# Hybrid convolution and attention block with a squared-ReLU MLP

A Trainium2 kernel in Tile, and a series of changes to it. Each change is traced through the code, then its result is given.

The kernel projects the normalised input through `w_in`, runs attention, a short convolution and gates, mixes them, and ends with a two-layer MLP and a final scaling into `out`. Large products go through `Group` and `Unit`, which replace a two-by-two block product by seven products such as A11, S2 and A22. `Pipe.step` overlaps them: in one step a new product is split into F32R high and low parts, the product of two steps before is evicted from PSUM, and the previous one issues its matmuls. Attention runs as `Visit` objects popped in such steps, and small jobs are deferred by `pipe.fill`. Pools with tags and fixed `bufs` hold the tiles, DRAM tiles carry intermediate results between phases, and the waits that Tile derives from tile accesses order the engines.

## The inputs

The reference program's inputs, by name, type and shape:

~~~text
x: float32 [1, 512, 2048]
g_mix: float32 [1, 2048]
w_in: float32 [1, 2048, 10248]
b_f: float32 [1, 8]
b_gate: float32 [1, 4096]
conv_w: float32 [1, 3, 1024]
w_conv_out: float32 [1, 1024, 2048]
w_attn_out: float32 [1, 1024, 2048]
w_mix_out: float32 [1, 2048, 2048]
g_mlp: float32 [1, 2048]
w_ff1: float32 [1, 2048, 8192]
w_ff2: float32 [1, 8192, 2048]
g_final: float32 [2048]
~~~

## The kernel

This version passes the check below. Parts that the changes do not touch are left out, as marked.

~~~python
from contextlib import ExitStack
import concourse.bass as bass
import concourse.tile as tile
from concourse import mybir
from concourse._compat import with_exitstack
from concourse.masks import make_identity
F32 = mybir.dt.float32
F32R = mybir.dt.float32r
BF16 = mybir.dt.bfloat16
AF = mybir.ActivationFunctionType
ALU = mybir.AluOpType
AX = mybir.AxisListType
P = 128
S = 512
D = 2048
KT = D // P
NT = S // P
HS = S // 2
CW = D // 2
CT = CW // P
AW = D // 2
NH = AW // P
DFF = 4 * D
EPS = 1e-6
NEG = -1.0e30
COL_K, COL_Q = 3 * CW + AW, 3 * CW
COL_AV = 3 * CW + 2 * AW
COL_F = COL_AV + AW
COL_GC = COL_F + NH
COL_GA = COL_GC + D
VW = AW // 4
V1W = (AW // 2 + NH) // 2
QSCALE = float(P) ** -0.5
WBUF, SHIFT, PAD = 33 * 64, 16, 16
ORDER = ("A11", "A12", "S4", "S2", "S3", "S1", "A22")
SUMS = ((1, 2), (3, 4))
LATER = 3
PLACE = {"A11": 0, "A12": 1, "S4": 2, "S2": 3, "S1": 4, "S3": 5, "A22": 6}
@with_exitstack
def tile_hybrid_block(ctx: ExitStack, tc, x, g_mix, w_in, b_f, b_gate, conv_w, w_conv_out,
                      w_attn_out, w_mix_out, g_mlp, w_ff1, w_ff2, g_final, out):
    nc = tc.nc
    x, out = x[0], out[0]
    w_in, w_conv_out, w_attn_out, w_mix_out = w_in[0], w_conv_out[0], w_attn_out[0], w_mix_out[0]
    w_ff1, w_ff2 = w_ff1[0], w_ff2[0]
    const = ctx.enter_context(tc.tile_pool(name="const", bufs=1))
    stat = ctx.enter_context(tc.tile_pool(name="stat", bufs=2))
    main = ctx.enter_context(tc.tile_pool(name="main", bufs=1))
    pp = ExitStack()
    psum = pp.enter_context(tc.tile_pool(name="psum", bufs=1, space=bass.MemoryType.PSUM, reuse_waits="tile"))
    dram = ctx.enter_context(tc.tile_pool(name="dram", bufs=1, space=bass.MemoryType.DRAM))
    def phase(name):
        return tc.tile_pool(name=name, bufs=1, reuse_waits="tile")
    def bank(i, name):
        return psum.tile([P, S], F32, tag=f"p{i}", name=name)
    def pair(i, dt, name):
        return main.tile([P, 2, D], dt, tag=f"t{i}", name=name)
    def otile(shape, name, dt=F32):
        return main.tile(shape, dt, tag="o", name=name, bufs=5)
    v_d = dram.tile([NT, P, AW], F32, name="v_d")
    kq_d = dram.tile([2, NH, P, S], F32, name="kq_d")
    z_d = dram.tile([3, CT, P, S], F32, name="z_d")
    g_d = dram.tile([2, KT, P, S], F32, name="g_d")
    y_d = dram.tile([CT, P, S], F32, name="y_d")
    a_d = dram.tile([CT, P, S], F32, name="a_d")
    x1_d = dram.tile([NT, P, D], F32, name="x1_d")
    s_d = [dram.tile([P, 2, 4, 7, HS], F32, name=f"s_d{i}") for i in range(DFF // 1024)]
    warm = const.tile([P, 1], F32, name="warm")
    nc.vector.memset(warm, 0.0)
    nc.scalar.activation(out=warm, in_=warm, func=AF.Square)
    ident = const.tile([P, P], F32, name="ident")
    make_identity(nc, ident)
    mhalf = const.tile([P, 1], F32, name="mhalf")
    nc.gpsimd.memset(mhalf, -0.5)
    NV = 4 * KT + 3 * CT
    cols = const.tile([P, NV], F32, name="cols")
    bf = const.tile([P, NH], F32, name="bf")
    fl = const.tile([P, NT, NH], F32, name="fl")
    gmixT, gmlpT = cols[:, 0:KT], cols[:, KT:2 * KT]
    bgT = cols[:, 2 * KT:4 * KT]
    cwT = cols[:, 4 * KT:]
    def split(src, hi, lo):
        nc.scalar.activation(out=hi, in_=src, func=AF.Copy)
        nc.vector.tensor_tensor(out=lo, in0=src, in1=hi.bitcast(F32), op=ALU.subtract)
    def sub(out, a, b):
        nc.vector.tensor_tensor(out=out, in0=a, in1=b, op=ALU.subtract)
    def add(out, a, b):
        nc.vector.tensor_tensor(out=out, in0=a, in1=b, op=ALU.add)
    def parts(shape, at=0):
        q, w = shape[1:]
        return tuple(main.tile([P, WBUF], F32R, tag=tag, name=tag, bufs=2)[:, at:at + q * w]
                     .rearrange("p (q c) -> p q c", q=q) for tag in ("th", "tl"))
    otile([P, 2, V1W], "lay")
    for i in range(4):
        main.tile([P, KT // 2, V1W], F32, tag=f"x{i}", name="lay")
    main.tile([P, PAD], F32, tag="pad", name="lay")
# ... lines 97 to 99 left out
    for i in range(8):
        bank(i, "lay")
    def mm_cols(ps, Sx, hi, lo, first, extra=None, late=0):
        ps = ps[0].rearrange("p (j s) -> p j s", j=2)
        nq = hi.shape[1]
        for qs in (range(nq - late), range(nq - late, nq)):
            for part, q in [(part, q) for part in range(2) for q in qs]:
# ... lines 107 to 112 left out
                for j in range(2):
# ... lines 114 to 118 left out
                    else:
                        nc.tensor.matmul(o, lo[:, q, js], Sh, start=False, stop=q == nq - 1, skip_group_check=True)
    def mm_rows(ps, Sx, hi, lo, first):
        nq, w = hi.shape[1], hi.shape[2]
        nb = Sx(0)[0].shape[-1] // P
        outs = [ps[b][:, :w] if len(ps) == nb else ps[0][:, b * w:(b + 1) * w] for b in range(nb)]
        blocks = [slice(b * P, (b + 1) * P) for b in range(nb)]
        for part in range(2):
            for q in range(nq):
                Sh, Sl = Sx(q)
                if part == 0:
                    for b, (o, ts) in enumerate(zip(outs, blocks)):
                        begin = first and q == 0 and (b == 0 or len(ps) == nb)
                        nc.tensor.matmul(o, Sh[:, ts], hi[:, q, :], start=begin, stop=False, skip_group_check=True)
                    for o, ts in zip(outs, blocks):
                        nc.tensor.matmul(o, Sl[:, ts], hi[:, q, :], start=False, stop=False, skip_group_check=True)
                else:
                    for o, ts in zip(outs, blocks):
                        nc.tensor.matmul(o, Sh[:, ts], lo[:, q, :], start=False, stop=q == nq - 1,
                                         skip_group_check=True)
    def mm_blocks(ps, Sx, hi, lo, first):
        for b, o in enumerate(ps):
            ts = slice(b * P, (b + 1) * P)
            mm_rows((o,), lambda q: tuple(e[:, ts] for e in Sx(q)), hi, lo, first)
    def moving(t):
        return lambda q: (t[:, 0, q, :], t[:, 1, q, :])
    free = [0, 1, 2, 3]
    class Pipe:
        def __init__(self):
            self.cur = self.last = self.old = None
            self.todo, self.n, self.visits = {}, 0, []
        def fill(self, wait, work):
            self.todo.setdefault(self.n + wait, []).append(work)
        def drain(self):
            for n in sorted(self.todo):
                for work in self.todo.pop(n):
                    work()
        def step(self, p=None, sub=None, after=None, early=None, guest=False):
            last, cur, old = self.last, self.cur, self.old
            self.last, self.old = cur, last
            if early:
                last.evict()
                early(p)
            visit = self.visits.pop(0) if guest and self.visits else None
            if visit:
                p.high()
                visit.first()
            if sub:
                sub()
            if p:
                p.split()
            if visit:
                visit.second()
            if after:
                after()
            if last and not early:
                last.evict()
            if old:
                old.finish()
            for work in self.todo.pop(self.n, ()):
                work()
            if cur:
                cur.go()
            self.cur = p
            self.n += 1
        def end(self):
            while self.cur or self.last or self.old:
                self.step()
    pipe = Pipe()
    class Product:
        def __init__(self, mm, ps, first, move, src, shape, shift, extra=None):
            self.mm, self.ps, self.first, self.move, self.src = mm, ps, first, move, src
            self.shape, self.shift, self.more = shape, shift, extra if isinstance(extra, tuple) else (extra,) if extra else ()
            self.hi, self.evict, self.finish = None, lambda: None, lambda: None
        def high(self):
            self.hi, self.lo = parts(self.shape, self.shift)
            nc.scalar.activation(out=self.hi, in_=self.src, func=AF.Copy)
# ... lines 196 to 199 left out
        def go(self):
            self.mm(self.ps(), self.move, self.hi, self.lo, self.first, *self.more)
    class Group:
        order = ((0, 0), (1, 0), (1, 1), (0, 1))
        def __init__(self, view, c1, c2, w, ST, mm, banks, put, scale=1.0, extra={}):
            self.extra = extra
            self.view, self.cs, self.w, self.ST, self.mm, self.banks = view, (c1, c2), w, ST, mm, banks
            self.put, self.scale, self.at, self.X, self.A = put, scale, {}, {}, {}
        def load(self, i, j):
            t = main.tile([P, KT // 2, self.w], F32, tag=f"x{free[0]}", name=f"x{i}{j}")
# ... lines 210 to 220 left out
        def product(self, n, ij, which, first):
            return Product(self.mm, self.acc(which), first, self.ST(n), self.X[ij], [P, KT // 2, self.w],
                           SHIFT if self.w == HS else 0, self.extra.get(n))
        def snap(self, which, scale=1.0):
            s, ps = otile([P, 2, self.w], "o"), self.A[which]
            if len(ps) == 1:
# ... lines 227 to 231 left out
            return s
        def plus(self, s, which, scale=1.0):
            ps = self.A[which]
            if len(ps) == 1:
# ... lines 236 to 243 left out
        def done(self, *ij):
            free.append(self.at.pop(ij))
            self.X.pop(ij)
        def begin(self, keep=False, late=False):
            r = self.r = {}
            for ij in ((0, 0), (1, 0)):
                if ij not in self.at:
                    self.load(*ij)
            p = self.product("A11", (0, 0), "a", True)
            def evict():
                r["s1"] = self.snap("a")
            p.evict = evict
            pipe.step(p, guest=True)
            p = self.product("A12", (1, 0), "b", True)
            p.evict = lambda: self.plus(r["s1"], "b")
            p.finish = lambda: self.put(0, 0, r["s1"])
            if keep and not late:
                for ij in ((1, 1), (0, 1)):
                    if ij not in self.at:
                        self.load(*ij)
                self.turns = self.turned()
            else:
                self.turns = None
            pipe.step(p, after=next(self.turns) if self.turns else None)
            if not keep:
                self.done(0, 0)
                self.done(1, 0)
        def turned(self, two=False):
            x00, x01, x10, x11 = (self.X[ij] for ij in ((0, 0), (0, 1), (1, 0), (1, 1)))
            def both():
                sub(x01, x11, x01)
                add(x00, x00, x01)
# ... lines 276 to 290 left out
            def fetch():
                if ahead:
                    ahead.load(*ahead.order[len(ahead.at)])
            def s3():
                r["d1"] = self.snap("d", self.scale)
            def s2():
                r["s2"] = self.snap("a")
# ... lines 298 to 301 left out
            def put1():
                self.put(1, 1, r["d1"])
                self.put(0, 1, r["s4"])
# ... lines 305 to 335 left out
    def manual():
        E = mybir.EngineType
        return tc.manual_schedule(engines={E.PE, E.DVE, E.Activation, E.Pool, E.SP})
    def eights(t, w=S):
        return tuple(t[:, e].rearrange("p (k s) -> p k s", s=w) for e in range(2))
    def wchunk(view, k0, c0, slot):
        raw = main.tile([P, 4, S], F32, tag=f"x{slot}", name="raw")
# ... lines 343 to 347 left out
    def slot(slots):
        turns[0] += 1
        return slots[turns[0] % len(slots)]
    def gemm_t(view, kt, c0, act, banks, consume, slots=(0, 3, 2)):
# ... lines 352 to 360 left out
        for j in range(4):
            consume(j, ps[j])
    def mm3(ps, xh, xl, hi, lo, first, last):
        nc.tensor.matmul(ps, xh, hi, start=first, stop=False)
        nc.tensor.matmul(ps, xh, lo, start=False, stop=False)
        nc.tensor.matmul(ps, xl, hi, start=False, stop=last)
    def gemm_n(view, kt, c0, act, banks, consume, toks=range(NT), slots=(0, 3, 2), between={}):
        ps = {t: bank(i, "pn") for t, i in zip(toks, banks)}
        for k0 in range(0, kt, 4):
            hi, lo = wchunk(view, k0, c0, slot(slots))
            for q in range(4):
                k = k0 + q
                A = {t: act(k, t) for t in toks}
# ... lines 374 to 379 left out
    def rstd_of(part):
        n = part.shape[1] if len(part.shape) == 3 else 1
        v, r = (stat.tile([P, 2], F32, tag=name, name=name)[:, :n] for name in ("v", "r"))
# ... lines 383 to 385 left out
    def square_part(src, part, junk):
        nc.scalar.activation(out=junk, in_=src, func=AF.Square, scale=D ** -0.5, accum_out=part)
    class Quarters:
        def __init__(self, ph, gT):
# ... lines 390 to 394 left out
            self.h2 = self.quad(ph.tile([P, 2, D], F32, tag="h", name="h2"))
            self.H = {(0, 0): self.h1[:, 1], (1, 0): self.h1[:, 0], (0, 1): self.h2[:, 1], (1, 1): self.h2[:, 0]}
        def moving(self, n):
            return moving(self.ST[n])
        def quad(self, t):
            return t.rearrange("p e (q s) -> p e q s", q=KT // 2)
        def tiles(self, n):
            self.ST[n] = self.quad(pair(PLACE[n], F32R, n))
        def put(self, n, src, ts=slice(0, HS)):
            split(src[:, :, ts], self.ST[n][:, 0, :, ts], self.ST[n][:, 1, :, ts])
        def block(self, xt, part, t):
            r = rstd_of(part)
            i, ts = t // 2, slice(t % 2 * P, (t % 2 + 1) * P)
            dg = const.tile([P, P], F32, tag="dg", name="dg", bufs=2)
# ... lines 409 to 424 left out
        def sums(self):
            H = self.H
# ... lines 427 to 437 left out
    for t in range(NT):
# ... lines 439 to 443 left out
        if t == 0:
            rows = main.tile([NV, P], F32, tag="x3", name="rows")
# ... lines 446 to 454 left out
    ss1 = const.tile([P, NT, 5], F32, name="ss1")
# ... lines 456 to 458 left out
    def squares(t):
        for i in range(4):
            square_part(xin[t][:, i * S:(i + 1) * S], ss1[:, t, i:i + 1], junk[:, i * S:(i + 1) * S])
# ... lines 462 to 469 left out
    def store_v(c0, w):
        def put(i, j, v):
            c = c0 + j * w
            n = min(w, AW - c)
            nc.gpsimd.dma_start(out=v_d[2 * i:2 * i + 2, :, c:c + n].rearrange("t p c -> p t c"), in_=v[:, :, :n])
            if n < w:
                add(fl[:, 2 * i:2 * i + 2, :], v[:, :, n:], bf.unsqueeze(1).to_broadcast([P, 2, NH]))
        return put
    def store_kq(hp):
        def put(i, j, v):
            nc.gpsimd.dma_start(out=kq_d[j, 2 * hp:2 * hp + 2, :, i * HS:(i + 1) * HS].rearrange("b p c -> p b c"), in_=v)
        return put
    cV = COL_AV + AW // 2
    gV1 = Group(w_in, cV, cV + V1W, V1W, Q1.moving, mm_rows, ((0, 1), (2, 3), (6, 7), (4, 5)), store_v(AW // 2, V1W))
    gV0 = Group(w_in, COL_AV, COL_AV + VW, VW, Q1.moving, mm_rows, ((4,), (3,), (6,), (7,)), store_v(0, VW))
    def kq(hp, banks):
        return Group(w_in, COL_K + hp * HS, COL_Q + hp * HS, HS, Q1.moving, mm_cols, banks, store_kq(hp), QSCALE,
                     extra={"S3": "first"})
    def steady(n):
        return ((2 + n % 2,), (3 - n % 2,), (0,), (1,))
    heads = [gV0] + [kq(hp, ((a,), (3,), (3 + hp % 2 * 3,), (7,))) for hp, a in enumerate((0, 1, 2, 5))]
    for g in heads:
        g.begin()
        g.order = ((1, 1), (0, 1), (0, 0), (1, 0))
    pipe.end()
    Q1.sums()
    ph.close()
    ph = ExitStack()
    pb = ph.enter_context(phase("pb"))
    def at(name, tag, shape=None, dt=F32):
        return pb.tile(shape or [P, S], dt, tag=tag, name=name, bufs=1 + (tag == "vv"))
    TAGS = ("kT", "qT", "vv", "p", "pt", "vv")
    for tag in TAGS:
        at("lay", tag, [P, S + 2])
    ut = at("ut", "p")
    nc.gpsimd.memset(ut, 1.0)
    nc.gpsimd.affine_select(out=ut[:, :P], in_=ut[:, :P], compare_op=ALU.is_ge, fill=0.0, base=0,
                            pattern=[[1, P]], channel_multiplier=-1)
    identb = const.tile([P, P], BF16, name="identb")
    nc.vector.tensor_copy(identb, ident)
    maskb = const.tile([P, P], BF16, name="maskb")
    nc.gpsimd.memset(maskb, 0.0)
    nc.gpsimd.affine_select(out=maskb, in_=maskb, compare_op=ALU.is_ge, fill=NEG, base=0,
                            pattern=[[-1, P]], channel_multiplier=1)
    cparts = pb.tile([96, S], BF16, name="cparts")
    nc.gpsimd.memset(cparts, 0.0)
    sel = pb.tile([96, NH, P], BF16, name="sel")
# ... lines 517 to 520 left out
    fa, lf = const.tile([P, NT, NH], F32, name="fa"), const.tile([P, NT, NH], F32, name="lf")
    cn = const.tile([P, NT, NH], F32, name="cn")
    def log_forget():
        nc.scalar.activation(out=fa, in_=fl, func=AF.Abs)
        nc.scalar.activation(out=fa, in_=fa, func=AF.Exp, scale=-1.0)
# ... lines 526 to 528 left out
    class Visit:
        def __init__(self, first, second=lambda: None):
            self.first, self.second = first, second
    made = {}
    def summed():
        pc = bank(4, "pc")
        for t in range(NT):
            nc.tensor.matmul(pc[:NH, t * P:], lf[:, t, :], ut[:, :S - t * P], start=(t == 0), stop=(t == NT - 1))
        ncT = made["ncT"] = at("ncT", "pt", [NH, S])
        nc.vector.tensor_scalar(out=ncT, in0=pc[:NH, :], scalar1=-1.0, scalar2=None, op0=ALU.mult)
    def parted():
        ncT, pcn = made["ncT"], bank(5, "pcn")
        for t in range(NT):
            nc.tensor.transpose(pcn[:, t * NH:(t + 1) * NH], ncT[:, t * P:(t + 1) * P], ident[:NH, :NH])
        c1, c1b = at("c1", "p", [NH, S]), otile([NH, S], "c1b", BF16)
        nc.vector.tensor_copy(cparts[0:NH, :], ncT)
        nc.vector.tensor_tensor(out=c1, in0=ncT, in1=cparts[0:NH, :], op=ALU.subtract)
        nc.vector.tensor_copy(cparts[32:32 + NH, :], c1)
        nc.vector.tensor_copy(c1b, c1)
        nc.vector.tensor_tensor(out=c1, in0=c1, in1=c1b, op=ALU.subtract)
        nc.vector.tensor_copy(cparts[64:64 + NH, :], c1)
        nc.vector.tensor_scalar(out=cn.rearrange("p t h -> p (t h)"), in0=pcn[:, :NT * NH], scalar1=-1.0,
                                scalar2=None, op0=ALU.mult)
    ROWS = ((0, 1), (2,), (3,))
    class Rows:
        def __init__(self, h, rows):
            self.h, self.at, self.n = h, [], 0
            for qi in rows:
                self.at.append((qi, self.n))
                self.n += (qi + 1) * P
        def fetch(self):
            for name, k in (("kT", 0), ("qT", 1)):
                made[name] = at(name, name)
                nc.gpsimd.dma_start(out=made[name], in_=kq_d[k, self.h])
            vv = made["vv", self.h] = at("vv", "vv").rearrange("p (t c) -> p t c", t=NT)
            nc.gpsimd.dma_start(out=vv, in_=v_d[:, :, self.h * P:(self.h + 1) * P].rearrange("t p c -> p t c"))
        def scores(self, i):
            self.sc = bank((5, 7)[i % 2], "sc")
            for qi, c in self.at:
                n, qs = (qi + 1) * P, slice(qi * P, (qi + 1) * P)
                o = self.sc[:, c:c + n]
                nc.tensor.matmul(o, made["qT"][:, qs], made["kT"][:, :n], start=True, stop=False)
                nc.tensor.matmul(o, sel[:, self.h, :], cparts[:, :n], start=False, stop=False)
                nc.tensor.matmul(o[:, qs], identb, maskb, start=False, stop=True)
        def weigh(self):
            self.p, self.sm, bias = at("p", "p"), [], []
            for qi, c in self.at:
                nm = stat.tile([P, 1], F32, tag="nm", name="nm")
                nc.vector.tensor_reduce(out=nm, in_=self.sc[:, c:c + (qi + 1) * P], axis=AX.X, op=ALU.max, negate=True)
                bias.append(stat.tile([P, 1], F32, tag="bias", name="bias"))
                c_q = cn[:, qi, self.h:self.h + 1]
                nc.vector.scalar_tensor_tensor(out=bias[-1], in0=nm, scalar=c_q, in1=c_q, op0=ALU.subtract, op1=ALU.add)
            for (qi, c), b in zip(self.at, bias):
                self.sm.append(stat.tile([P, 1], F32, tag="sm", name="sm"))
                cs = slice(c, c + (qi + 1) * P)
                nc.scalar.activation(out=self.p[:, cs], in_=self.sc[:, cs], func=AF.Exp, bias=b, accum_out=self.sm[-1])
        def normed(self):
            for (qi, c), sm in zip(self.at, self.sm):
                rs = stat.tile([P, 1], F32, tag="rs", name="rs")
# ... lines 588 to 590 left out
        def turned(self):
            self.tp = bank(6, "tp")
            for c in range(0, self.n, P):
                nc.tensor.transpose(self.tp[:, c:c + P], self.p[:, c:c + P], ident)
        def kept(self):
            self.pt = at("pt", "pt")
            nc.vector.tensor_copy(self.pt[:, :self.n], self.tp[:, :self.n])
        def out(self):
            if self.at[0][0] == 0:
                made["o"] = bank(4, "o")
            for qi, c in self.at:
                for ki in range(qi + 1):
                    nc.tensor.matmul(made["o"][:, qi * P:(qi + 1) * P], made["vv", self.h][:, ki, :],
                                     self.pt[:, c + ki * P:c + (ki + 1) * P], start=(ki == 0), stop=(ki == qi))
        def stored(self):
            ov = otile([P, S], "ov")
            nc.scalar.activation(out=ov, in_=made["o"], func=AF.Copy)
            nc.gpsimd.dma_start(out=a_d[self.h], in_=ov)
    rows = [Rows(h, r) for h in range(NH) for r in ROWS]
    def visit(i):
        def of(k):
            return rows[k] if 0 <= k < len(rows) else None
        a, b, c = of(i - 2), of(i - 1), of(i)
        def first():
            if a:
                a.out()
            if b:
                b.turned()
            if c:
                c.scores(i)
            if b:
                b.kept()
            if c:
                c.weigh()
            if a and a.at[-1][0] == NT - 1:
                a.stored()
            if c and c.at[-1][0] == NT - 1 and i + 1 < len(rows):
                rows[i + 1].fetch()
        return Visit(first, c.normed if c else lambda: None)
    def put_z(g):
        def put(i, j, v):
            f = 4 * (g % 2) + 2 * j
            nc.gpsimd.dma_start(out=z_d[g // 2, f:f + 2, :, i * HS:(i + 1) * HS].rearrange("b p c -> p b c"), in_=v)
        return put
    def put_g(f):
        def put(i, j, v):
            for b in range(2):
                k = j * KT + f + b
                nc.scalar.activation(out=v[:, b, :], in_=v[:, b, :], func=AF.Sigmoid, bias=bgT[:, k:k + 1])
            nc.gpsimd.dma_start(out=g_d[j, f:f + 2, :, i * HS:(i + 1) * HS].rearrange("b p c -> p b c"), in_=v)
        return put
    class Conv:
        def __init__(self, f):
            self.f = f
        def fetch(self):
            self.cv, self.cc, self.cb = (at(n, n) for n in ("kT", "qT", "vv"))
            for k, t in enumerate((self.cb, self.cc, self.cv)):
                nc.gpsimd.dma_start(out=t, in_=z_d[k, self.f])
# ... lines 649 to 653 left out
        def tap(self, i):
            return cwT[:, i * CT + self.f:i * CT + self.f + 1]
        def second(self):
            for i in (1, 2):
                nc.vector.scalar_tensor_tensor(out=self.y, in0=self.u[:, i:S + i], scalar=self.tap(i), in1=self.y,
                                               op0=ALU.mult, op1=ALU.add)
            nc.vector.tensor_tensor(out=self.y, in0=self.cb, in1=self.y, op=ALU.mult)
            nc.gpsimd.dma_start(out=y_d[self.f], in_=self.y)
    def apart(i):
        spare = bank(i, "spare")
        def extra(q, Sh, h):
            if q == 4:
                nc.tensor.matmul(spare[:, :192], h[:, :P], Sh[:, :192], start=True, stop=True)
        return {"S4": extra}
    def projected(n, c1, c2, put):
        return Group(w_in, c1, c2, HS, Q1.moving, mm_cols, steady(n) if n < 13 else ((6,), (7,), (4,), (5,)), put)
    zs = [projected(n, g * S, g * S + HS, put_z(g)) for n, g in enumerate((4, 2, 0, 5, 3, 1))]
    gates = [projected(len(zs) + n, COL_GC + f * P, COL_GA + f * P, put_g(f)) for n, f in enumerate(range(0, KT, 2))]
    convs = [Conv(f) for f in range(CT)]
    acts = {}
    def raws():
        for src, tags in ((y_d, (0, 1)), (a_d, (2, 3))):
            for i in range(2):
                for k in range(4):
                    yield src, tags[i], 4 * i + k
    todo = list(enumerate(raws()))
    def take(n):
        for e, (src, tag, k) in [todo.pop(0) for _ in range(min(n, len(todo)))]:
            if tag not in acts:
                acts[tag] = eights(pair(tag, F32R, "act"))
            raw = at("raw", TAGS[e % len(TAGS)])
            nc.gpsimd.dma_start(out=raw, in_=src[k])
            hi, lo = acts[tag]
            pipe.fill(1, lambda raw=raw, hi=hi, lo=lo, k=k: split(raw, hi[:, k % 4, :], lo[:, k % 4, :]))
    def during(g):
        def first_z(n):
            if n == "S4":
                pipe.fill(0, log_forget)
                rows[0].fetch()
            elif n == "S3":
                pipe.visits += [Visit(summed), Visit(parted)] + [visit(i) for i in range(len(rows) + 2)]
        def gate(n):
            i = gates.index(g)
            if i < CT // 2 and n in ("S4", "S1"):
                job = convs[2 * i + (n == "S1")]
                job.fetch()
                pipe.fill(2, job.first)
                pipe.fill(3, job.second)
            if g is gates[-1] and n != "S4":
                take({"S3": 3, "S2": 3, "A22": 4, "S1": 4}[n])
        return first_z if g is zs[0] else gate if g in gates else lambda n: None
    seq = heads + [gV1] + zs + gates
    with manual():
        for g, after in zip(seq, seq[1:] + [None]):
# ... lines 708 to 713 left out
    def acted(*tags):
        return lambda k: tuple(e[:, k % 4, :] for e in acts[tags[k // 4]])
# ... lines 716 to 719 left out
    M = {}
    M[0, 0], M[0, 1], M[1, 0] = (eights(pair(i, F32R, "m"), HS) for i in (4, 5, 6))
    M[1, 1] = eights(pc_.tile([P, 2, D], F32R, tag="h", name="m"), HS)
    for c in range(4):
        held = main.tile([P, 4, S], F32, tag="x1", name="held")
        def gate(k, j, c=c):
            t = otile([P, S], "gt")
            nc.sync.dma_start(out=t, in_=g_d[k, 4 * c + j])
            return t
        def cons_cv(j, ps, held=held, gate=gate):
            g = gate(0, j)
            nc.vector.tensor_tensor(out=held[:, j, :], in0=ps, in1=g, op=ALU.mult)
# ... lines 732 to 741 left out
    ss2 = const.tile([P, NT, 5], F32, name="ss2")
    nc.vector.memset(ss2[:, :, 4:5], EPS)
    def rows_block(*at):
        t = main.tile([P, 2, 2, S], F32, tag="x1", name="x1")
# ... lines 746 to 749 left out
    def mact(k, t):
        hi, lo = M[t // 2, k // 8]
        ts = slice(t % 2 * P, (t % 2 + 1) * P)
        return hi[:, k % 8, ts], lo[:, k % 8, ts]
# ... lines 754 to 763 left out
    class Blocks:
# ... lines 765 to 769 left out
        def piece(self, k, names):
            t = main.tile([P, 4, 2, 2, HS], F32R, tag=f"t{k}", name="ST")
            self.T[k] = t
            for e, name in enumerate(names):
                self.at[name] = (k, e)
        def moving(self, n):
            def f(q):
                k, e = self.at[n, q // 2]
                return self.T[k][:, e, 0, q % 2, :], self.T[k][:, e, 1, q % 2, :]
            return f
        def put(self, name, c, src):
            k, e = self.at[name, c]
            split(src, self.T[k][:, e, 0], self.T[k][:, e, 1])
        def turn(self, i, c, banks=(6, 7)):
            self.F[i, c] = [bank(b, "ptr").rearrange("p (two s) -> p two s", two=2) for b in banks]
            for q, pt in enumerate(self.F[i, c]):
                for par in range(2):
                    k = 2 * q + par
                    for t in range(2):
                        nc.tensor.transpose(pt[:, par, t * P:(t + 1) * P], X1[i, c][:, t, k * P:(k + 1) * P], ident)
# ... lines 790 to 805 left out
        def split_first(self, c):
            self.put("A11", c, self.F[0, c][0])
            self.put("A12", c, self.F[0, c][1])
# ... lines 809 to 834 left out
    def first(c):
        Q2.turn(0, c)
        Q2.gained(0, c)
        Q2.split_first(c)
    def second(c):
        Q2.turn(1, c)
        Q2.gained(1, c)
# ... lines 842 to 846 left out
    def first2():
        Q2.turn(0, 2)
        Q2.gained(0, 2)
# ... lines 850 to 852 left out
    def first3():
        Q2.turn(0, 3, (4, 5))
        rows_block((1, 2), (1, 3))
    gemm_n(w_mix_out, KT, 2 * S, mact, (0, 1), add_into(2), (2, 3),
           between={0: first3, 1: lambda: Q2.split_first(2), 2: lambda: Q2.split_banks(3)})
    def sums2():
        Q2.sums(2)
        Q2.gained(0, 3)
    gemm_n(w_mix_out, KT, 3 * S, mact, (2, 3), add_into(3), (2, 3), between={0: lambda: second(2), 1: sums2})
    Q2.piece(6, [(n, 3) for n in ("S2", "S4", "S3", "S1")])
    common, turned = const.tile([P, 1], F32, name="common"), const.tile([P, NT], F32, name="turned")
    ms, ones = const.tile([P, NT], F32, name="ms"), const.tile([P, P], F32, tag="dg", name="ones", bufs=2)
    def squares_of_rows():
        nc.vector.memset(ones, 1.0 / S)
        nc.vector.tensor_reduce(out=ms, in_=ss2, axis=AX.X, op=ALU.add)
        nc.gpsimd.tensor_tensor(out=turned, in0=ms, in1=mhalf.to_broadcast([P, NT]), op=ALU.pow)
# ... lines 869 to 872 left out
    def factors(pt):
        mean, back = (const.tile([P, 1], F32, name=n) for n in ("mean", "back"))
# ... lines 875 to 880 left out
    def put_u(g):
        quarters, at = {}, {}
        def square(v, out):
            nc.scalar.activation(out=out, in_=v, func=AF.Square)
        def sums(j):
            r = at[j] = pf.tile([P, 7, HS], F32, tag="r", name="r")
            if j == 0:
                nc.scalar.activation(out=r[:, 0:2], in_=held.pop(0), func=AF.Copy)
            else:
                square(quarters[0, j], r[:, 0:2])
            low = quarters[1, j]
            square(low[:, 1, :], r[:, 5, :])
            square(low[:, 0, :], low[:, 0, :])
            add(r[:, 4, :], low[:, 0, :], r[:, 5, :])
            sub(r[:, 3, :], r[:, 0, :], low[:, 0, :])
            sub(r[:, 2, :], r[:, 4, :], r[:, 0, :])
            sub(r[:, 6, :], r[:, 1, :], r[:, 2, :])
        def store(j):
            r = at[j]
            h = pf.tile([P, 7, HS], F32R, tag="rh", name="rh")
            nc.scalar.activation(out=h, in_=r, func=AF.Copy)
            nc.vector.tensor_tensor(out=r, in0=r, in1=h.bitcast(F32), op=ALU.subtract)
            q = 2 * (g % 2) + j
            nc.gpsimd.dma_start(out=s_d[g // 2][:, 0, q], in_=h.bitcast(F32))
            nc.gpsimd.dma_start(out=s_d[g // 2][:, 1, q], in_=r)
        def put(i, j, v):
            nc.scalar.activation(out=v, in_=v, func=AF.Relu, scale=common)
            quarters[i, j] = v
            if (i, j) == (0, 0):
                c = pf.tile([P, 2, HS], F32, tag="c", name="c")
                square(v, c)
                held.append(c)
            elif j == 0 or ((0, 1) in quarters and (1, 1) in quarters):
                for n, work in zip(SUMS[j], (sums, store)):
                    pipe.fill(n + LATER * (j == 1 and g == DFF // S - 1), lambda work=work: work(j))
        return put
    def ff1(g, banks):
        return Group(w_ff1, g * S, g * S + HS, HS, Q2.moving, mm_cols, banks, put_u(g),
                     extra={"A11": lambda q, *_: Q2.turn(1, 3) if q == KT // 2 - 1 else None, "S4": (None, 2), "S3": "first"}
                     if g == 0 else {"S3": "first"} if g < 2 else apart(0) if g % 3 == 2 else {})
    ph.close()
    ph = ExitStack()
    pf = ph.enter_context(phase("pf"))
    n = turns[0] + 1
    free[:] = [(0, 3, 2)[(n + i) % 3] for i in range(3)] + [1]
    def banks1(g):
        if g == 0:
            return (4,), (0,), (1,), (7,)
        return (2 + 2 * (g % 2),), (3,), (1 if g < DFF // S - 1 else 2,), (7 if g < DFF // S - 1 else 5,)
    groups = [ff1(g, banks1(g)) for g in range(DFF // S)]
    US = ((4, ("A11", "A12")), (0, ("S2", "S3")), (1, ("S1", "A22")), (2, ("S4",)))
    NSEG, NW = DFF // 1024, 1024
    sums_of = [{} for _ in range(NSEG)]
    def load_sums(seg, k):
        if seg == NSEG:
            return
        place, names = US[k]
        t = main.tile([P, 2, 4, len(names), HS], F32R, tag=f"t{place}", name="us")
        for e in range(2):
            nc.gpsimd.dma_start(out=t[:, e].bitcast(F32), in_=s_d[seg][:, e, :, 2 * k:2 * k + len(names)])
        for e, n in enumerate(names):
            sums_of[seg][n] = moving(t[:, :, :, e])
    pg = ExitStack()
    kept, x1, late, begun = {}, {}, {}, set()
    def banks2(i, name):
        return [bank(b, name) for b in ((0, 1), (2, 3), (6, 7), (4, 5))[i]]
    def places():
        for i in range(2):
            late[i] = pair((6, 3)[i], F32, "x1")
            x1[2 * i], x1[2 * i + 1] = late[i][:, 0], late[i][:, 1]
    def residual(i, c):
        old = late["pl"].tile([P, 2, S], F32, tag="old", name="old", bufs=2)
        nc.gpsimd.dma_start(out=old, in_=x1_d[2 * i:2 * i + 2, :, c * S:(c + 1) * S].rearrange("t p c -> p t c"))
        xs = late[i][:, :, c * S:(c + 1) * S]
        return lambda: add(xs, xs, old)
    def load_gain():
        ph.close()
        late["pl"] = pg.enter_context(phase("pl"))
        late["gf"] = late["pl"].tile([P, D], F32, tag="h", name="gf")
        nc.gpsimd.dma_start(out=late["gf"], in_=g_final.partition_broadcast(P))
    class Unit:
        order = ((0, 0), (1, 0), (0, 1), (1, 1))
        def __init__(self, seg, cg):
            self.seg, self.cg, self.at, self.X, self.A, self.u = seg, cg, {}, {}, {}, None
            self.end = seg == NSEG - 1
            self.final = self.end and cg == 1
        def load(self, i, j):
            self.at[i, j] = free.pop(0)
            t = self.X[i, j] = main.tile([P, 4, S], F32, tag=f"x{self.at[i, j]}", name=f"y{i}{j}")
# ... lines 970 to 972 left out
        def done(self, *ij):
            free.append(self.at.pop(ij))
# ... lines 975 to 984 left out
        def product(self, n, src, which, first, *outs):
            p = Product(mm_blocks if self.final and n == "S4" else mm_rows, self.acc(which), first,
                        lambda q: sums_of[self.seg][n](q), src, [P, 4, S], 0)
            def evict():
                for i, j, end in outs:
                    for e in range(2):
                        self.into(i, j, e, which, end and self.end)
            p.evict = evict
            return p
# ... lines 994 to 1006 left out
        def gain(self, t, c):
            xs = x1[t][:, c * S:(c + 1) * S]
            nc.vector.tensor_tensor(out=xs, in0=xs, in1=late["gf"][:, c * S:(c + 1) * S], op=ALU.mult)
        def minus(self, o, a, b):
            return lambda: sub(o, a, b)
        def run(self, ahead, hook):
# ... lines 1013 to 1015 left out
            def fetch():
                ahead.load(*order[len(ahead.at)])
            if u is None:
                pipe.step(self.product("A11", X[0, 0], "a", True, (0, 0, False)),
                          after=self.minus(X[0, 0], X[0, 1], X[0, 0]))
                t1 = X[0, 0]
            else:
                pipe.step(self.product("A11", X[0, 0], "a", True, (0, 0, False)))
                t1 = u[:, 1]
                self.done(0, 0)
                fetch()
            hook("A11")
            if u is None:
                u = main.tile([P, 2, 4, S], F32, tag="t5", name="t2")
            pipe.step(self.product("A12", X[1, 0], "b", begin, *(((0, 0, True),) if self.end else ())),
                      **{"after" if self.u is None else "sub": self.minus(u[:, 0], X[1, 1], t1)})
            pipe.step(self.product("S2", u[:, 0], "a", False, (1, 0, False)), self.minus(X[0, 1], X[1, 1], X[0, 1]))
            hook("S2")
            pipe.step(self.product("S3", X[0, 1], "d", True, (1, 1, False)), self.minus(u[:, 0], X[1, 0], u[:, 0]))
            self.done(1, 0)
            fetch()
            self.done(0, 1)
            fetch()
            pipe.step(self.product("S1", t1, "a", False, (1, 1, True)))
            if self.u is None:
                self.done(0, 0)
                fetch()
# ... lines 1043 to 1050 left out
        def close(self):
            X, u = self.X, self.u
            pipe.step(self.product("A11", X[0, 0], "a", True, (0, 0, False)), self.minus(X[0, 1], X[1, 1], X[0, 1]))
            pipe.step(self.product("S3", X[0, 1], "d", True, (1, 1, False)), self.minus(u[:, 0], X[1, 1], u[:, 1]))
            pipe.step(self.product("S2", u[:, 0], "a", False, (1, 0, False)),
                      self.minus(X[0, 1], X[1, 0], u[:, 0]))
            pipe.step(self.product("A22", X[0, 1], "d", False, (1, 0, True)))
            pipe.step(self.product("S1", u[:, 1], "a", False, (1, 1, True)))
            pipe.step(self.product("A12", X[1, 0], "b", False, (0, 0, True)))
            low = []
            def early(p):
                low.append(rstd_of(ss3[:, 2:4, :]))
                p.high()
                rows_out(2, low[0][:, 0:1])
            pipe.step(self.product("S4", X[1, 1], "a", False), after=lambda: rows_out(3, low[0][:, 1:2]), early=early)
            pipe.step()
            self.into(0, 1, 0, "a", True)
            for t in (0, 1):
                self.gain(t, 2)
            r = rstd_of(ss3[:, 0, :])
            self.into(0, 1, 1, "a", True)
            rows_out(0, r)
            rows_out(1, rstd_of(ss3[:, 1, :]))
            pipe.end()
    def rows_out(t, r):
        rows_t = slice(t * P, (t + 1) * P)
        xt = x1[t]
        nc.scalar.activation(out=xt[:, 0:2 * S], in_=xt[:, 0:2 * S], func=AF.Copy, scale=r)
        nc.scalar.dma_start(out=out[rows_t, 0:2 * S], in_=xt[:, 0:2 * S])
        c = slice(2 * S if t > 1 else 3 * S, None)
        nc.vector.scalar_tensor_tensor(out=xt[:, c], in0=xt[:, c], scalar=r, in1=late["gf"][:, c], op0=ALU.mult,
                                       op1=ALU.mult)
        if t < 2:
            nc.vector.tensor_scalar(out=xt[:, 2 * S:3 * S], in0=xt[:, 2 * S:3 * S], scalar1=r, scalar2=None, op0=ALU.mult)
        nc.sync.dma_start(out=out[rows_t, 2 * S:], in_=xt[:, 2 * S:])
    LOADS = ("S4", "S1")
    units = [Unit(seg, cg) for seg in range(NSEG) for cg in range(2)]
    def during(unit):
        seg, cg = unit.seg, unit.cg
        def hook(n):
            if n == "A11" and (seg, cg) == (0, 0):
                places()
            if cg == 0 and n == ("A11" if seg else "S1"):
                load_sums(seg, 3)
            if n == "S2" and (seg, cg) == (0, 0):
                load_sums(0, 2)
            if n == "S2" and 1 <= seg <= 4:
                work = residual((2 * seg + cg) % 2, (2 * seg + cg - 2) // 2)
                pipe.fill(2, work)
            if n == "S4" and (seg, cg) == (0, 1):
                load_gain()
            if cg == 1 and n != "A11":
                load_sums(seg + 1, ("S2", "S1", "S4").index(n))
        return hook
    ss3 = const.tile([P, NT, 5], F32, name="ss3")
    nc.vector.memset(ss3[:, :, 4:5], EPS)
    with manual():
        g0 = groups[0]
        for ij in ((0, 0), (1, 0), (1, 1), (0, 1)):
            g0.load(*ij)
        g0.begin(True, True)
        squares_of_rows()
        Q2.gained(1, 3)
        behind = []
        Q2.sums(3, behind)
        mean = []
        def at(n):
            if n == "S4":
                mean.append(mean_of_rows())
                for work in behind:
                    work()
            elif n == "S3":
                factors(mean[0])
# ... lines 1124 to 1130 left out
_INS = ['x', 'g_mix', 'w_in', 'b_f', 'b_gate', 'conv_w', 'w_conv_out', 'w_attn_out', 'w_mix_out', 'g_mlp',
        'w_ff1', 'w_ff2', 'g_final']
_OUTS = [((1, 512, 2048), 'float32')]
def kernel(**inputs):
# ... lines 1135 to 1141 left out
    for name in _INS:
        a = _np.ascontiguousarray(inputs[name])
        arrays[f"in_{name}_dram"] = a
        args.append(nc.dram_tensor(f"in_{name}_dram", a.shape, _mybir.dt.from_np(a.dtype), kind="ExternalInput").ap())
    for i, (shape, dtype) in enumerate(_OUTS):
        dt = _mybir.dt.from_np(_np.dtype(dtype))
        args.append(nc.dram_tensor(f"out_{i}_dram", shape, dt, kind="ExternalOutput").ap())
# ... lines 1149 to 1154 left out
~~~

## The check

Each version is built for the chip and then run in the instruction-level simulator with its race detector on. The run must end, and the outputs must be finite and agree with the reference within bounds. A version can fail by a data race (a PSUM bank conflict among them), a semaphore race, a deadlock, NaN or inf, wrong values, a read of memory that it has not written, or a refusal by the build. The simulator fills memory that was never written with NaN and refuses most reads of bytes that still belong to an earlier tile. Tile gives a tile its slot at its first write; tiles of one tag take their slots in the order in which the code first writes them, while other ready work may be reordered; a deadlock over slots is found when the kernel is built.

## Change 1, to the kernel above

This one passes the check and is taken as given; a later change starts from it.

~~~diff
--- before.py
+++ after.py
@@ -497,8 +497,8 @@
     ph = ExitStack()
     pb = ph.enter_context(phase("pb"))
     def at(name, tag, shape=None, dt=F32):
-        return pb.tile(shape or [P, S], dt, tag=tag, name=name, bufs=1 + (tag == "vv"))
-    TAGS = ("kT", "qT", "vv", "p", "pt", "vv")
+        return pb.tile(shape or [P, S], dt, tag=tag, name=name)
+    TAGS = ("kT", "qT", "vv", "p", "pt", "ov")
     for tag in TAGS:
         at("lay", tag, [P, S + 2])
     ut = at("ut", "p")
~~~

## Change 2, to the kernel above

~~~diff
--- before.py
+++ after.py
@@ -1081,8 +1081,10 @@
         nc.vector.scalar_tensor_tensor(out=xt[:, c], in0=xt[:, c], scalar=r, in1=late["gf"][:, c], op0=ALU.mult,
                                        op1=ALU.mult)
         if t < 2:
-            nc.vector.tensor_scalar(out=xt[:, 2 * S:3 * S], in0=xt[:, 2 * S:3 * S], scalar1=r, scalar2=None, op0=ALU.mult)
-        nc.sync.dma_start(out=out[rows_t, 2 * S:], in_=xt[:, 2 * S:])
+            nc.sync.dma_start(out=out[rows_t, 3 * S:], in_=xt[:, 3 * S:])
+            c = slice(S, 3 * S)
+            nc.vector.tensor_scalar(out=xt[:, c], in0=xt[:, c], scalar1=r, scalar2=None, op0=ALU.mult)
+        nc.sync.dma_start(out=out[rows_t, c], in_=xt[:, c])
     LOADS = ("S4", "S1")
     units = [Unit(seg, cg) for seg in range(NSEG) for cg in range(2)]
     def during(unit):
~~~

For `t < 2`, `rows_out` now stores the columns from `3 * S` first, then scales columns `S` to `3 * S` on the Vector engine and stores them separately. Two things are to be checked: whether every column of `xt` is multiplied by `r` exactly once across the Scalar and Vector instructions, and whether the `nc.scalar` and `nc.sync` DMAs together write each column of `out` once with its final value.

The Scalar instruction `nc.scalar.activation(out=xt[:, 0:2 * S], ..., scale=r)` covers columns 0 to 1023 for every `t`. For `t < 2` the Vector engine scales columns 1536 to 2047 with `scalar_tensor_tensor`; then `c = slice(S, 3 * S)` makes `tensor_scalar` multiply columns 512 to 1535 by `r`. The two spans share columns 512 to 1023, so these 512 columns are multiplied by `r` twice and all others once. For `t > 1` the slice stays `2 * S` onward and nothing overlaps.

The stores overlap in the same columns: `nc.scalar.dma_start` writes `out[rows_t, 0:2 * S]`, and the last `nc.sync.dma_start` writes `S` to `3 * S`. `tensor_scalar` overwrites bytes that the first of these DMAs reads, so it waits for that DMA, and the `nc.sync` store waits for `tensor_scalar`. The doubly scaled values therefore land last. In rows 0 to 255, columns 512 to 1023 of `out` carry the square of the row's factor: finite numbers, but wrong in one eighth of the output.

Verdict: it gives wrong values.

Result: the version gave wrong values.

~~~text
output 0 (1, 512, 2048): relative error 3.490e-01 (under 2e-2 is asked for); farthest at (0, 168, 897): -0.21275374293327332 for -35.36568832397461
~~~

## Change 3, on top of change 1

~~~diff
--- before.py
+++ after.py
@@ -540,13 +540,13 @@
         ncT, pcn = made["ncT"], bank(5, "pcn")
         for t in range(NT):
             nc.tensor.transpose(pcn[:, t * NH:(t + 1) * NH], ncT[:, t * P:(t + 1) * P], ident[:NH, :NH])
-        c1, c1b = at("c1", "p", [NH, S]), otile([NH, S], "c1b", BF16)
+        c1, c1b, c2 = at("c1", "p", [NH, S]), at("c1b", "ov", [NH, S], BF16), at("c2", "vv", [NH, S])
         nc.vector.tensor_copy(cparts[0:NH, :], ncT)
         nc.vector.tensor_tensor(out=c1, in0=ncT, in1=cparts[0:NH, :], op=ALU.subtract)
         nc.vector.tensor_copy(cparts[32:32 + NH, :], c1)
         nc.vector.tensor_copy(c1b, c1)
-        nc.vector.tensor_tensor(out=c1, in0=c1, in1=c1b, op=ALU.subtract)
-        nc.vector.tensor_copy(cparts[64:64 + NH, :], c1)
+        nc.vector.tensor_tensor(out=c2, in0=c1, in1=c1b, op=ALU.subtract)
+        nc.vector.tensor_copy(cparts[64:64 + NH, :], c2)
         nc.vector.tensor_scalar(out=cn.rearrange("p t h -> p (t h)"), in0=pcn[:, :NT * NH], scalar1=-1.0,
                                 scalar2=None, op0=ALU.mult)
     ROWS = ((0, 1), (2,), (3,))
@@ -560,8 +560,9 @@
             for name, k in (("kT", 0), ("qT", 1)):
                 made[name] = at(name, name)
                 nc.gpsimd.dma_start(out=made[name], in_=kq_d[k, self.h])
-            vv = made["vv", self.h] = at("vv", "vv").rearrange("p (t c) -> p t c", t=NT)
-            nc.gpsimd.dma_start(out=vv, in_=v_d[:, :, self.h * P:(self.h + 1) * P].rearrange("t p c -> p t c"))
+        def values(self):
+            made["vv"] = at("vv", "vv").rearrange("p (t c) -> p t c", t=NT)
+            nc.gpsimd.dma_start(out=made["vv"], in_=v_d[:, :, self.h * P:(self.h + 1) * P].rearrange("t p c -> p t c"))
         def scores(self, i):
             self.sc = bank((5, 7)[i % 2], "sc")
             for qi, c in self.at:
@@ -600,10 +601,10 @@
                 made["o"] = bank(4, "o")
             for qi, c in self.at:
                 for ki in range(qi + 1):
-                    nc.tensor.matmul(made["o"][:, qi * P:(qi + 1) * P], made["vv", self.h][:, ki, :],
+                    nc.tensor.matmul(made["o"][:, qi * P:(qi + 1) * P], made["vv"][:, ki, :],
                                      self.pt[:, c + ki * P:c + (ki + 1) * P], start=(ki == 0), stop=(ki == qi))
         def stored(self):
-            ov = otile([P, S], "ov")
+            ov = at("ov", "ov")
             nc.scalar.activation(out=ov, in_=made["o"], func=AF.Copy)
             nc.gpsimd.dma_start(out=a_d[self.h], in_=ov)
     rows = [Rows(h, r) for h in range(NH) for r in ROWS]
@@ -626,6 +627,8 @@
                 a.stored()
             if c and c.at[-1][0] == NT - 1 and i + 1 < len(rows):
                 rows[i + 1].fetch()
+            if a and a.at[-1][0] == NT - 1 and b:
+                b.values()
         return Visit(first, c.normed if c else lambda: None)
     def put_z(g):
         def put(i, j, v):
@@ -666,7 +669,7 @@
                 nc.tensor.matmul(spare[:, :192], h[:, :P], Sh[:, :192], start=True, stop=True)
         return {"S4": extra}
     def projected(n, c1, c2, put):
-        return Group(w_in, c1, c2, HS, Q1.moving, mm_cols, steady(n) if n < 13 else ((6,), (7,), (4,), (5,)), put)
+        return Group(w_in, c1, c2, HS, Q1.moving, mm_cols, steady(n), put)
     zs = [projected(n, g * S, g * S + HS, put_z(g)) for n, g in enumerate((4, 2, 0, 5, 3, 1))]
     gates = [projected(len(zs) + n, COL_GC + f * P, COL_GA + f * P, put_g(f)) for n, f in enumerate(range(0, KT, 2))]
     convs = [Conv(f) for f in range(CT)]
@@ -692,6 +695,8 @@
                 rows[0].fetch()
             elif n == "S3":
                 pipe.visits += [Visit(summed), Visit(parted)] + [visit(i) for i in range(len(rows) + 2)]
+            elif n == "S2":
+                pipe.fill(2, rows[0].values)
         def gate(n):
             i = gates.index(g)
             if i < CT // 2 and n in ("S4", "S1"):
~~~

The change loads `vv` in a separate `values`, moves `c1b`, `c2` and the stored output to tags `ov` and `vv`, and gives the last projection the `steady` banks. Two things are to be checked: whether `c2` is first written to the `vv` slot before `rows[0].values` claims it, and whether each later `values` call falls after the previous head's last `out` and before its own head's first.

`parted` is the second visit appended at S3's hook. Let F be the step that takes `summed`, the value of `self.n` at that hook; with the steps behind it open to visits, `parted` is taken in F+1, and F+3 would still do, because `step` runs a visit ahead of the filed work. S2's hook follows S3's in the list in `gate`, so `pipe.fill(2, rows[0].values)` files the load under F+3. `c2` is written and last read inside `parted`, by the copy into `cparts[64:64 + NH, :]`. The `vv` slot passes to `values` after an access that is already issued, so its wait closes no circle. The first `out` is in `visit(2)`, the fifth visit, and a step pops at most one, so it comes no sooner than F+4.

For a later head, `b.values()` runs in visit 3h+4, where `a` is `rows[3 * h + 2]` and `b` is the next head's first entry. `a.out()` stands above it in the same `first`, so all reads of the old `made["vv"]` are coded earlier. `b` becomes `a` one visit later, when its `out` reads the new tile. Behind head 7 `b` is None, and no load is issued. Every `out` meets its own head's values. The last projection, n = 13, takes banks 3, 2, 0 and 1, as every odd n before it does.

Verdict: it passes the check.

Result: the version passed the check.

## Change 4, on top of change 3

~~~diff
--- before.py
+++ after.py
@@ -627,8 +627,6 @@
                 a.stored()
             if c and c.at[-1][0] == NT - 1 and i + 1 < len(rows):
                 rows[i + 1].fetch()
-            if a and a.at[-1][0] == NT - 1 and b:
-                b.values()
         return Visit(first, c.normed if c else lambda: None)
     def put_z(g):
         def put(i, j, v):
~~~

The change removes from `visit` the call `b.values()` made when a head's last row has passed `out`. Two things are to be checked: whether `made["vv"]` holds the columns of `v_d` for `self.h` whenever `out` reads it, and whether the `vv` slot is released by the last `out` before `Conv.fetch` writes `cb` there.

`rows` holds three entries for each of `NH` = 8 heads, and `rows[0].h` is 0. With `b.values()` gone, the one remaining call is `pipe.fill(2, rows[0].values)`, which loads `v_d[:, :, 0:128]` once. `out` reads `made["vv"][:, ki, :]`, a key that carries no head. `fetch` still loads `kT` and `qT` for each head through `rows[i + 1].fetch()`, so the weights in `pt` belong to heads 1 to 7 while the values they multiply belong to head 0. `a_d[0]` is right and `a_d[1]` to `a_d[7]` are not.

The `vv` slot now belongs to one tile that the `out` matmuls of all eight heads read. `Conv.fetch` claims the tag with `self.cb`, and its DMA gets the slot only when those readers are done, so no read meets foreign or unwritten bytes.

Nothing is therefore refused and every number is finite. `raws` carries all eight blocks of `a_d` into `acts`, the operands of the following projection, so seven of eight heads feed wrong sums into the output.

Verdict: it gives wrong values.

Result: the version gave wrong values.

~~~text
output 0 (1, 512, 2048): relative error 1.662e-01 (under 2e-2 is asked for); farthest at (0, 0, 1420): -6.420875072479248 for 4.13153600692749
~~~

## Change 5, on top of change 3

~~~diff
--- before.py
+++ after.py
@@ -487,7 +487,7 @@
                      extra={"S3": "first"})
     def steady(n):
         return ((2 + n % 2,), (3 - n % 2,), (0,), (1,))
-    heads = [gV0] + [kq(hp, ((a,), (3,), (3 + hp % 2 * 3,), (7,))) for hp, a in enumerate((0, 1, 2, 5))]
+    heads = [gV0] + [kq(hp, ((a,), (3,), (6,), (7,))) for hp, a in enumerate((0, 1, 2, 5))]
     for g in heads:
         g.begin()
         g.order = ((1, 1), (0, 1), (0, 0), (1, 0))
@@ -1033,7 +1033,7 @@
             if u is None:
                 u = main.tile([P, 2, 4, S], F32, tag="t5", name="t2")
             pipe.step(self.product("A12", X[1, 0], "b", begin, *(((0, 0, True),) if self.end else ())),
-                      **{"after" if self.u is None else "sub": self.minus(u[:, 0], X[1, 1], t1)})
+                      after=self.minus(u[:, 0], X[1, 1], t1))
             pipe.step(self.product("S2", u[:, 0], "a", False, (1, 0, False)), self.minus(X[0, 1], X[1, 1], X[0, 1]))
             hook("S2")
             pipe.step(self.product("S3", X[0, 1], "d", True, (1, 1, False)), self.minus(u[:, 0], X[1, 0], u[:, 0]))
~~~

The change gives every `kq` group bank 6 as its third accumulator and always passes the subtraction into `u[:, 0]` at the A12 step as `after`. Two things are to be checked: whether bank 6 is evacuated by its previous user before each `kq` group accumulates there, and whether `u[:, 0]` is written after its earlier readers and before the S2 product splits it.

The third bank of the four `kq` groups was 3, 6, 3, 6 and is now 6 each time; with `a` in (0, 1, 2, 5) every group has four different banks, such as 0, 3, 6, 7. `begin`, which runs for all heads in advance, issues only A11 into accumulator "a" and A12 into "b". The remaining products follow group by group over `seq`. `step` calls `last.evict()` ahead of `cur.go()`, where `last` issued its matmuls one step before. The read of accumulator "c", which S4 fills, stands in the evict of the S1 product and is therefore coded ahead of the next group's S4 matmuls. Tag `p6` has one slot, and its next tile waits only for reads already issued.

The subtraction reads `X[1, 1]` and `t1` and writes `u[:, 0]`. As `after` it runs behind `p.split()` in the same A12 step, and that split takes `X[1, 0]`, which the subtraction does not touch. A carried `t1` is `u[:, 1]`, the other half of `u`. Splits of earlier products on `u[:, 0]` lie in earlier steps. The next reader, the S2 product, is split in the following step. Operands and result are unchanged.

Verdict: it passes the check.

Result: the version passed the check.

## Change 6, on top of change 3

~~~diff
--- before.py
+++ after.py
@@ -545,8 +545,8 @@
         nc.vector.tensor_tensor(out=c1, in0=ncT, in1=cparts[0:NH, :], op=ALU.subtract)
         nc.vector.tensor_copy(cparts[32:32 + NH, :], c1)
         nc.vector.tensor_copy(c1b, c1)
-        nc.vector.tensor_tensor(out=c2, in0=c1, in1=c1b, op=ALU.subtract)
-        nc.vector.tensor_copy(cparts[64:64 + NH, :], c2)
+        nc.vector.tensor_tensor(out=c1, in0=c1, in1=c1b, op=ALU.subtract)
+        nc.vector.tensor_copy(cparts[64:64 + NH, :], c1)
         nc.vector.tensor_scalar(out=cn.rearrange("p t h -> p (t h)"), in0=pcn[:, :NT * NH], scalar1=-1.0,
                                 scalar2=None, op0=ALU.mult)
     ROWS = ((0, 1), (2,), (3,))
~~~

In `parted`, the second subtraction again writes `c1` in place, and the third part of `cparts` is copied from `c1`, while `c2` is still declared. Two things are to be checked: whether the declared but unwritten `c2` leaves the `vv` slot free for `rows[0].values`, and whether `c1` holds the right remainder when it is copied into `cparts[64:64 + NH, :]`.

`at("c2", "vv", [NH, S])` still declares a tile, but no instruction writes or reads it. A slot is given at the first write, so `c2` takes none, just as the "lay" tiles of the loop over `TAGS` take none. The first writer under tag `vv` in pool `pb` is the DMA of `rows[0].values`, and no earlier tile of that tag stands before it.

`c1` receives `ncT` minus `cparts[0:NH, :]`. Two copies read that remainder, into `cparts[32:32 + NH, :]` and into `c1b`, and both are coded ahead of the subtraction that overwrites it. The subtraction has `out` and `in0` on the same elements of `c1`, so each element replaces only itself. The Trainium skill's page "VectorE: DVE Perf Modes" gives `tensor_tensor` no 2-port mode, so no second port writes half a tensor ahead. `c1` then holds the first remainder less its BF16 part, and the next copy takes that into `cparts[64:64 + NH, :]`. In tag `p`, `c1` follows `ut`, read last in `summed`, one visit earlier. The three parts are the same numbers.

Verdict: it passes the check.

Result: the version passed the check.
